# A change to a kernel

A Trainium2 kernel in raw Bass. Each change is traced through the code before it is run; then its result is given, and at the end why.

## The inputs

From the reference program:

~~~python
D_MODEL = 1024
BATCH = 1
SEQ = 512
DEPTH = 2
N_MIXERS = 2
N_NSA_LAYERS = (DEPTH + 1) // 2
N_HGRN_LAYERS = DEPTH // 2
NSA_HEADS = 16
NSA_KV_GROUPS = 4
NSA_GROUP_SIZE = NSA_HEADS // NSA_KV_GROUPS
NSA_HEAD_DIM = D_MODEL // NSA_HEADS
NSA_Q_DIM = NSA_HEADS * NSA_HEAD_DIM
NSA_KV_DIM = NSA_KV_GROUPS * NSA_HEAD_DIM
NSA_IN_DIM = NSA_Q_DIM + 6 * NSA_KV_DIM + 3 * NSA_HEADS
CMP_BLOCK = 32
CMP_STRIDE = 16
SEL_BLOCK = 64
N_SELECT = 8
WINDOW = 512
Q_BLOCK = 32
FORCED_SCORE = 1.0e4
REL_BUCKETS = 32
REL_MAX_DISTANCE = 1024
HGRN_EXPAND = 128
HGRN_HEADS = D_MODEL // HGRN_EXPAND
HGRN_KEY_DIM = HGRN_EXPAND
HGRN_VALUE_DIM = D_MODEL // HGRN_HEADS
HGRN_F_DIM = HGRN_HEADS * HGRN_KEY_DIM
HGRN_IN_DIM = 2 * HGRN_F_DIM + 2 * D_MODEL
HGRN_CHUNK = 32
MOE_GROUPS = 4
MOE_EXPERTS_PER_GROUP = 4
MOE_EXPERTS = MOE_GROUPS * MOE_EXPERTS_PER_GROUP
MOE_TOP_K = 2
MOE_FF = 512
MOE_ROW_BLOCK = 128
NORM_EPS = 1e-6
HEAD_DIM = 64
D_FF = 2752
A_HEADS = 6
A_WIDTH = 384
def setup_inputs(seed=0):
    out = dict(first_inputs(seed))
    for name, value in second_inputs(seed + 1).items():
        if name != "x":
            out[name + "_2"] = value
    return out
def setup_inputs(seed=0):
    import zlib
    import numpy as np
    out = dict(_drawn_inputs(seed))
    spreads = {}
    factors = {'norm_g': 3.33,
     'nsa_q_gain': 8.0,
     'nsa_k_gain': 8.0,
     'nsa_cmp_pe': 6.578,
     'hgrn_lower_bounds': 7.655,
     'hgrn_out_gain': 6.9,
     'ffn1_norm_2': 3.292,
     'rwkv_a0_2': 2.866,
     'rwkv_k_k_2': 8.0,
     'rwkv_k_a_2': 4.81,
     'rwkv_ln_w_2': 5.805,
     'rwkv_ln_b_2': 8.0,
     'rwkv_vres_mu_2': 44.427,
     'rwkv_v0_2': 67.989,
     'dsa_kv_norm_2': 8.0,
     'ffn2_norm_2': 4.671,
     'final_norm_2': 22.117}
    for name, (base, spread) in spreads.items():
        noise = np.random.default_rng([zlib.crc32(name.encode()), seed]).standard_normal(out[name].shape)
        drawn = base * np.exp(spread * noise) if base else spread * noise
        out[name] = jnp.asarray(drawn.astype(out[name].dtype))
    for name, factor in factors.items():
        out[name] = (out[name] * factor).astype(out[name].dtype)
    return out
~~~

## The kernel

This version passes the check below. Parts that the changes do not touch are left out, as marked.

~~~python
from contextlib import ExitStack
from itertools import chain
import numpy as np
import concourse.bass as bass
from concourse import mybir
ALU = mybir.AluOpType
ACT = mybir.ActivationFunctionType
F32 = mybir.dt.float32
F32R = mybir.dt.float32r
I32 = mybir.dt.int32
AX = mybir.AxisListType.X
NEG = -1.0e30
# ... lines 13 to 15 left out
SLOT = 4096
ARENA = 26240
AEND = ARENA - 2048
# ... lines 19 to 21 left out
NG = NB - TAIL
# ... lines 23 to 45 left out
class Signal:
# ... lines 47 to 51 left out
    def mark(self, *key):
        self.n += self.step
        if key:
            self.table[key] = self.n
        return self.sem, self.step
    def also(self, *key):
        self.table[key] = self.n
    def at(self, *key):
        return self.sem, self.table[key] if self.final else 0
# ... lines 61 to 63 left out
    def wait_ge(self, sem, value):
        if value > self.known.get(id(sem), 0):
            self.known[id(sem)] = value
            self.e.wait_ge(sem, value)
    def chain(self):
        self.wait_ge(self.sem, self.n)
class Count:
# ... lines 71 to 74 left out
    reciprocal = tensor_tensor_scan = copy_predicated = max = match_replace = tensor_tensor_reduce = op
# ... lines 76 to 83 left out
    def take(self, key, *ends):
        i = self.n % len(self.bufs)
        self.n += 1
        self.place[key], self.before_it[key], self.ends[i] = i, self.ends[i], ends
        return self.bufs[i]
    def buf(self, key):
        return self.bufs[self.place.get(key, 0)]
    def before(self, key):
        return [signal.at(*event) for signal, *event in self.before_it[key]]
# ... lines 93 to 95 left out
def by_halves(x):
    return x.rearrange("p (a b) -> p b a", a=2)
def by_pairs(x):
# ... lines 99 to 104 stand in the diff
            if f is not None and 0 <= t - s < n:
                f(t - s)
def steps(n, *stages):
    for t in range(n + len(stages) - 1):
        for s, f in enumerate(stages):
# ... lines 110 to 112 left out
def build(nc, T, out):
    ctx = ExitStack()
    with ctx:
        def sb(name, shape, dt=F32):
# ... lines 117 to 127 left out
        wbuf, wbuf_r = both("wbuf", SLOT)
# ... lines 129 to 148 left out
        bias_in = [Signal(sem(f"bias_in{i}"), 16) for i in range(2)]
# ... lines 150 to 159 left out
        def ring(bufs):
            rings.append(Ring(bufs))
            return rings[-1]
# ... lines 163 to 169 left out
            def take(self, key, *ends):
                return all_banks.take((self.stage, key), *ends)
            def buf(self, key):
                return all_banks.buf((self.stage, key))
            def before(self, key):
                return all_banks.before((self.stage, key))
# ... lines 176 to 188 left out
            def f(self, *shape, of=arena):
                n = int(np.prod(shape))
                assert self.at + n <= self.end, (self.at, n, self.end)
                ap = of[:, self.at:self.at + n]
                self.at += n
                if len(shape) == 2:
                    ap = ap.rearrange("p (a b) -> p a b", a=shape[0])
                if len(shape) == 3:
                    ap = ap.rearrange("p (a b c) -> p a b c", a=shape[0], b=shape[1])
                return ap
        def sm(name, a=0, b=None):
            o, w = SOFF[name]
            return small[:, o + a:o + (w if b is None else b)]
# ... lines 202 to 204 left out
        ident, ones, blk = cn("ident"), cn("ones"), cn("blk")
# ... lines 206 to 243 left out
        def cut_hi(a, c, i):
# ... lines 245 to 254 left out
        def cut_lo(v, c, i):
            c, i = cut_at(c, i)
            if c is None:
                return
            j, off, w = c.pieces[i]
            src, _ = slots.buf((c.name, "job", j))
            hi, lo = pairs.buf((c.name, i))
            dve.wait_ge(*act.at(c.name, "hi", i))
            v.tensor_tensor(lo[:, 0:w], src[:, off:off + w], hi[:, 0:w].bitcast(F32), ALU.subtract) \
                .then_inc(*dve.mark(c.name, "lo", i))
        def lin3_pe(p, c, ps, pieces, name, count, rh, rl, end, kt=8, ready=None, first=0, stacked=False):
# ... lines 266 to 307 left out
        def tok3_pe(p, c, ps, pieces, name, width, rh, rl, end, ready=None):
# ... lines 309 to 341 left out
        def rms_act(a, name, ps, m, dst, bias=None, split=False):
# ... lines 343 to 357 left out
        def rms_dve(v, name, m, dst, gain, bias=None, lo=None):
# ... lines 359 to 535 left out
        ar = Arena()
        Rb = ar.f(16, 512)
        pre.slices = [(arena[:, 4096 + i * SLOT:4096 + (i + 1) * SLOT], weights_in[NSLOT + i]) for i in range(4)]
        ar = Arena(20480)
# ... lines 540 to 543 left out
        pre.ps = Banks("pre")
        pre.cuts = None
# ... lines 546 to 632 left out
                v.tensor_copy(pre.rrow[0:16, hf * 320:hf * 320 + 320], pre.ps.buf(("row", hf))[0:16, 0:320]) \
                    .then_inc(*dve.mark("pre", "row", hf))
        nsa = Stage("nsa")
        ar = Arena()
        ar.at = 8192
        nsa.hl = Arena().r(8, 512)
        nsa.q = ar.f(8, 512)
# ... lines 640 to 646 stand in the diff
        mark = ar.at
        nsa.kcf, nsa.vcf = ar.f(1056), ar.f(1056)
        nsa.kc, nsa.vc = (x[:, 0:1024].rearrange("p (a b) -> p a b", a=2) for x in (nsa.kcf, nsa.vcf))
        nsa.raw = [[ar.f(512), ar.f(512)] for _ in range(2)]
        nsa.cuts = Cuts("nsa", [tiles_job(T["nsa"][i]) for i in range(4)]
                        + [tiles_job(T["nsa"][5][:, 0:1024], n=1), rows_job(T["nsa"][4], 512)])
        nsa.ps = Banks("nsa")
        def bias_skew(s, side):
            sp.wait_ge(*bias_row_out.at("all"))
            s.dma_start(bass.AP(skew.tensor, 8 * side * 82048, [[82048, 8], [641, 128], [1, 640]]),
                        bass.AP(rdram.tensor, 8 * side * 640, [[640, 8], [0, 128], [1, 640]])).then_inc(*skewed[side].mark("all"))
        def bias_load(s, side):
            sp.wait_ge(*skewed[side].at("all"))
            s.dma_start(Rb[:, 8 - 8 * side:16 - 8 * side, :],
                        bass.AP(skew.tensor, 8 * side * 82048 + 127, [[640, 128], [82048, 8], [1, 512]])) \
                .then_inc(*bias_in[side].mark("all"))
# ... lines 663 to 665 left out
        def nsa_proj_sp(s):
            fetch_job(s, nsa.cuts, 2)
            sp.wait_ge(*dve.at("pre", "row", 1))
            s.dma_start(rdram, pre.rrow[0:16, :]).then_inc(*bias_row_out.mark("all"))
# ... lines 670 to 680 left out
        def nsa_proj_pe(p):
# ... lines 682 to 709 left out
            for side, buf in enumerate((nsa.kcf, nsa.vcf)):
# ... lines 711 to 716 left out
                pe.wait_ge(*act.at("nsa", "raw", 3))
# ... lines 718 to 725 left out
                p.transpose(bank[:, 0:65], nsa.raw[0][0][0:65, 0:128], ident[0:65, 0:65]) \
                    .then_inc(*pe.mark("nsa", "cmp turned", side))
            for aa in range(2):
                bank = nsa.ps.take(("kcmp", aa), (act, "nsa", "kcmp", aa))
                for e in nsa.ps.before(("kcmp", aa)):
                    pe.wait_ge(*e)
                pe.wait_ge(*act.at("nsa", "hid", 1, 1))
                p.matmul(bank[:, 0:31], sm("w2k"), nsa.hid[:, aa, 0:31], start=True, stop=True, skip_group_check=True) \
                    .then_inc(*pe.mark("nsa", "kcmp", aa))
                group_pe(p, ("nsa", "cnorm", aa), nsa.ps, blk, nsa.raw[aa][0][:, 0:31])
# ... lines 736 to 743 stand in the diff
                cut_hi(a, c, 2 * i + 3)
                cut_hi(a, c, 2 * i + 4)
                act.wait_ge(*pe.at("nsa", "raw", i))
                a.activation(in_halves((nsa.kc if i < 2 else nsa.vc)[:, i % 2, :]), by_pairs(nsa.ps.buf(("nsa", "raw", i))),
                             ACT.Copy).then_inc(*act.mark("nsa", "raw", i))
            def squares(i):
                sq, bank = in_halves(nsa.raw[i % 2][0]), by_pairs(nsa.ps.buf(("nsa", "proj", i, 0)))
# ... lines 751 to 753 left out
                else:
                    a.activation(in_halves(nsa_norm(i)[0]), bank, ACT.Identity, scale=nsa_norm(i)[1]).then_inc(*act.mark())
# ... lines 756 to 758 left out
            def root(i):
# ... lines 760 to 766 left out
                else:
                    act.wait_ge(*pe.at("nsa", "q sums", i))
                    a.activation(nsa.qr[:, i - 4].rearrange("p a b -> p (a b)"), nsa.ps.buf(("q sums", i))[:, 0:8], ACT.Sqrt,
                                 bias=qeps).then_inc(*act.mark("nsa", "q root", i))
# ... lines 771 to 786 left out
            for side in range(2):
                for aa in range(2):
                    act.wait_ge(*dve.at("nsa", "pev", side))
                    a.activation(nsa.hid[:, side * 2 + aa, 0:31],
                                 nsa.ps.buf(("cmp turned", side))[:, aa * 32:aa * 32 + 31], ACT.Silu,
                                 bias=nsa.pev[:, side:side + 1]).then_inc(*act.mark("nsa", "hid", side, aa))
            for aa in range(2):
                sq, rs = nsa.raw[aa]
                act.wait_ge(*pe.at("nsa", "kcmp", aa))
                a.activation(nsa.kcmp[:, aa, 0:31], nsa.ps.buf(("kcmp", aa))[:, 0:31], ACT.Copy) \
                    .then_inc(*act.mark("nsa", "kcmp", aa))
                act.chain()
                act.wait_ge(*pe.at("nsa", "cmp turned", 1))
                act.wait_ge(*pe.at("nsa", "q sums", 11))
                act.wait_ge(*dve.at("nsa", "norm", 3, "normed"))
                group_act(a, ("nsa", "cnorm", aa), nsa.ps, nsa.kcmp[:, aa, 0:31], sq[:, 0:31], rs[:, 0:31], 64)
        def nsa_proj_dve(v):
            c = nsa.cuts
# ... lines 805 to 810 stand in the diff
            pre_row_dve(v)
            def norm(i):
                dst, gain = nsa_norm(i)
                group_dve(v, ("nsa", "norm", i), dst, dst, nsa.raw[i % 2][1], gain)
            for i in range(12):
                cut_lo(v, c, 2 * i + 11)
                cut_lo(v, c, 2 * i + 12)
# ... lines 818 to 821 left out
            dve.wait_ge(*pe.at("nsa", "gates turned"))
            v.tensor_copy(nsa.gate, nsa.ps.buf("gates")[:, 0:192].rearrange("p (a b) -> p a b", a=4)) \
                .then_inc(*dve.mark("nsa", "gates"))
# ... lines 825 to 828 left out
                v.tensor_copy(nsa.vt[:, t4, :], nsa.ps.buf(("nsa", "v", t4))).then_inc(*dve.mark("nsa", "v", t4))
            for side in range(2):
                dve.wait_ge(*pe.at("nsa", "cmp1", side))
                if side:
                    dve.wait_ge(*pe.at("nsa", "cmp turned", 0))
                v.tensor_copy(nsa.raw[0][0][0:65, 0:128], nsa.ps.buf(("cmp1", side))[0:65, 0:128]) \
                    .then_inc(*dve.mark("nsa", "row", side))
                dve.wait_ge(*pe.at("nsa", "cmp turned", side))
                v.tensor_copy(nsa.pev[:, side:side + 1], nsa.ps.buf(("cmp turned", side))[:, 64:65]) \
                    .then_inc(*dve.mark("nsa", "pev", side))
# ... lines 839 to 847 stand in the diff
            dve.chain()
# ... lines 849 to 858 stand in the diff
        att.out = banks(7)
        att.lo = arena_r[:, 8192:12288].rearrange("p (k t) -> p k t", k=8)
        halves = (slice(0, 64), slice(64, 128))
        def att_head(tile, half):
# ... lines 863 to 1077 stand in the diff
            m.cuts = Cuts(name, [tiles_job(x) for x in srcs])
            m.ps = resid_bank
            return m
        def res_pe(p, m, moe):
            pe.also("edge", m.name)
# ... lines 1083 to 1270 left out
        def moe_pe(p, m):
# ... lines 1272 to 1322 left out
            def index():
                bank = m.rps.take("index", (dve, n, "index"))
                for e in m.rps.before("index"):
                    pe.wait_ge(*e)
                pe.wait_ge(*dve.at(n, "one hot"))
                for i in range(8):
                    t = p.matmul(bank[:, 0:NB + 1], m.Lt[:, i, :], m.Rt[:, i, :], start=i == 0, stop=i == 7,
                                 skip_group_check=True)
                t.then_inc(*pe.mark(n, "index"))
# ... lines 1332 to 1349 left out
            def up(b):
                xh, xl = m.xh[b % 2], m.xl[b % 2]
                for side, end in ((0, (act, n, "silu", b)), (1, (dve, n, "gated", b))):
# ... lines 1353 to 1355 left out
                    for j in range(4):
# ... lines 1357 to 1361 left out
                        for u in range(2):
                            k, cs = 2 * j + u, slice(u * 512, u * 512 + 512)
                            ks = slice(k * 128, k * 128 + 128)
# ... lines 1365 to 1368 left out
            def down(b):
# ... lines 1370 to 1375 left out
                for k in range(4):
# ... lines 1377 to 1380 left out
                    ks = slice(k * 128, k * 128 + 128)
# ... lines 1382 to 1397 left out
            def put(i, hf, dt):
                o, ks, hs = dt % 2 * 256, slice(dt * 128, dt * 128 + 128), slice(hf * 256, hf * 256 + 256)
# ... lines 1400 to 1468 left out
        def moe_act(a, m, norm=None, cuts=None):
# ... lines 1470 to 1486 left out
            for t4 in range(1, 4):
                for hf in range(2):
                    act.wait_ge(*pe.at(n, "row", t4, hf))
                    a.activation(m.rows[:, t4, hf * 512:hf * 512 + 512], m.rps.buf((t4, hf)), ACT.Copy,
                                 scale=m.rs[:, t4:t4 + 1]).then_inc(*act.mark(n, "row", t4, hf))
# ... lines 1492 to 1527 left out
            def y_hi(b):
# ... lines 1529 to 1531 left out
                for hf in range(2):
                    a.activation(m.yh[b - NG][:, hf * 512:hf * 512 + 512], ps.buf(("y", b, hf)), ACT.Copy,
                                 scale=m.share[:, b - NG:b - NG + 1]).then_inc(*act.mark(n, "y hi", b, hf))
# ... lines 1535 to 1842 left out
        ar = Arena()
# ... lines 1844 to 1846 left out
        hg.raw = Arena(2560).f(1024)
        ar = Arena(4 * 4096)
        hg.R0, hg.rows = ar.f(2, 8, 128), ar.f(2, 8, 128)
        hg.spans = Arena(5 * 4096).r(1024)
        ar = Arena(5 * 4096 + 1024)
        hg.places = ar.f(320)
        hg.after, hg.diag1 = hg.places[:, 0:128], hg.places[:, 288:320]
# ... lines 1854 to 1858 left out
        ar = Arena(ARENA - 4096)
# ... lines 1860 to 1862 left out
        hg.cuts = Cuts("hgrn", [rows_job(T["hgrn"][i], 512) for i in range(4)]
                       + [tiles_job(T["hgrn"][4 + i]) for i in range(4)])
        hg.ps = Banks("hgrn")
# ... lines 1866 to 1870 left out
        hg.cuts.next = hg.out
# ... lines 1872 to 2278 left out
            def output(h):
                act.wait_ge(*pe.at("hgrn", "o", h))
                a.activation(hg.q[:, h, :], hg.o.buf(h), ACT.Copy).then_inc(*act.mark("hgrn", "o", h))
                if h > 4:
                    act.wait_ge(*pe.at("hgrn", "spread", min(2 * h - 9, 3)))
                if h:
                    act.wait_ge(*pe.at("hgrn", "sums", h - 1))
                a.activation(hg.sq, hg.o.buf(h), ACT.Square).then_inc(*act.mark("hgrn", "sq", h))
# ... lines 2287 to 3162 left out
            def turn(u):
                h, qt = m.units[u]
                pb = m.Pb.buf(u)
                bank = ps.take(("dsa turned", u), (act, n, "dsa turned", u))
                for e in ps.before(("dsa turned", u)):
                    pe.wait_ge(*e)
                pe.wait_ge(*dve.at(n, "dsa scaled", u))
                for k in range(qt + 1):
                    t = p.transpose(bank[:, k * 128:k * 128 + 128], pb[:, k * 128:k * 128 + 128], ident)
                t.then_inc(*pe.mark(n, "dsa turned", u))
# ... lines 3173 to 3208 left out
            def exps(u):
                latents(u)
                w = (m.units[u][1] + 1) * 128
                pb, c = m.Pb.buf(u), m.st[u % 4]
                act.wait_ge(*dve.at(n, "masked", u))
                a.activation(pb[:, 0:w], pb[:, 0:w], ACT.Exp, scale=-1.0, bias=c[:, 0:1], accum_out=c[:, 4:5]) \
                    .then_inc(*act.mark(n, "dsa exp", u))
            def turn(u):
                w = (m.units[u][1] + 1) * 128
                pt = m.PT.take(u, (pe, n, "dsa values", u))
                for e in m.PT.before(u):
                    act.wait_ge(*e)
                act.wait_ge(*pe.at(n, "dsa turned", u))
                a.activation(pt[:, 0:w], ps.buf(("dsa turned", u))[:, 0:w], ACT.Copy).then_inc(*act.mark(n, "dsa turned", u))
            def values(u):
                h, qt = m.units[u]
                if qt == 3:
                    act.wait_ge(*pe.at(n, "dsa values", u))
                    if h > 1:
                        act.wait_ge(*pe.at(n, "dsa out", h // 2 - 1))
                    a.activation(m.olat[h % 2], m.ops.buf(("olat", h)), ACT.Copy).then_inc(*act.mark(n, "olat", h))
# ... lines 3230 to 3250 left out
            def scale(u):
                w = (m.units[u][1] + 1) * 128
                pb, c = m.Pb.buf(u), m.st[u % 4]
                dve.wait_ge(*act.at(n, "dsa exp", u))
                v.reciprocal(c[:, 4:5], c[:, 4:5]).then_inc(*dve.mark())
                dve.chain()
                v.tensor_scalar(pb[:, 0:w], pb[:, 0:w], c[:, 4:5], None, ALU.mult).then_inc(*dve.mark(n, "dsa scaled", u))
# ... lines 3258 to 3264 left out
            def take(key, *end):
                bank = ps.take(key, *end)
                for e in ps.before(key):
                    pe.wait_ge(*e)
                return bank
# ... lines 3270 to 3444 left out
            def take(what, end):
                bank = [m.cps.take((what, i, r), end(r)) for r in range(2)]
                for r in range(2):
                    for e in m.cps.before((what, i, r)):
                        pe.wait_ge(*e)
                return bank
# ... lines 3451 to 3574 left out
            def take(key, *end):
                bank = ps.take(key, *end)
                for e in ps.before(key):
                    pe.wait_ge(*e)
                return bank
# ... lines 3580 to 3671 left out
        PARTS = [(j, ks, t) for j in range(2) for ks in ((4, 5, 6, 7), (3, 0, 1, 2)) for t in range(4)]
# ... lines 3673 to 3841 left out
        fin.ps = Banks("fin")
# ... lines 3843 to 4064 left out
    out["nsa"] = np.concatenate([_tiles(w[:, cols], 4),
                                 _halved(_rows(np.concatenate([w[:, 1792:2048], w[:, 2304:2560]], axis=1))),
                                 _tiles(_pad(w[:, 2560:2608], 512), 4)], axis=0)
# ... lines 4068 to 4099 left out
        extra = a["rwkv_vres_w_in_2"][0] if l else np.zeros((1024, 16), f)
# ... lines 4101 to 4153 left out
~~~

## The check

Each version is built for the chip and then run in the instruction-level simulator with its race detector on. The run must end, and the outputs must be finite and agree with the reference within bounds. A version can fail by a data race, a semaphore race, a deadlock, NaN or inf, wrong values, a read of memory that it has not written, or a refusal by the build. The simulator fills memory that was never written with NaN and refuses most reads of bytes that still belong to an earlier tile.

## Change 1, to the kernel above

~~~diff
--- before.py
+++ after.py
@@ -99,6 +99,8 @@
     return x.rearrange("p (b a) -> p a b", a=2)
 def in_halves(x):
     return x.rearrange("p (a b) -> p a b", a=2)
+def by_branch(x):
+    return x.rearrange("p (b h w) -> p b h w", b=2, h=2)
 def pipeline(n, *stages):
     for t in range(n + len(stages) - 1):
         for s, f in enumerate(stages):
@@ -640,7 +642,7 @@
         nsa.ks, nsa.kw = ar.f(2, 512), ar.f(2, 512)
         nsa.vt = ar.f(4, 512)
         nsa.gate = ar.f(4, 48)
-        nsa.kcmp, nsa.vcmp = ar.f(2, 32), ar.f(2, 128)
+        nsa.kcmp, nsa.vcmp = ar.f(2, 32), ar.f(2, 4, 64)
         nsa.hid = ar.f(4, 32)
         nsa.pev = ar.f(2)
         nsa.qr, nsa.qs, nsa.qneg = ar.f(8, 4, 2), ar.f(8, 4, 2), ar.f(8, 4, 2)
@@ -736,8 +738,11 @@
                 bank = nsa.ps.take(("vcmp", aa), (dve, "nsa", "vcmp", aa))
                 for e in nsa.ps.before(("vcmp", aa)):
                     pe.wait_ge(*e)
-                p.matmul(bank[0:31, 0:128], nsa.hid[:, 2 + aa, 0:31], sm("w2v"), start=True, stop=True,
-                         skip_group_check=True).then_inc(*pe.mark("nsa", "vcmp", aa))
+                for z in range(4):
+                    half = z % 2
+                    t = p.matmul(bank[32 * z:32 * z + 31, 0:64], nsa.hid[:, 2 + aa, 0:31], sm("w2v", half * 64, half * 64 + 64),
+                                 start=True, stop=True, skip_group_check=True)
+                t.then_inc(*pe.mark("nsa", "vcmp", aa))
         def nsa_proj_act(a):
             c = nsa.cuts
             for i in range(4):
@@ -805,6 +810,7 @@
             dve.wait_ge(*inputs_in.at("all"))
             for buf, of in ((nsa.kcf, "pe_k"), (nsa.vcf, "pe_v")):
                 v.tensor_copy(buf[:, 1024:1056], sm(of)).then_inc(*dve.mark())
+            v.memset(nsa.vcmp, 0.0).then_inc(*dve.mark("nsa", "vcmp zero"))
             for i in range(4):
                 cut_lo(v, c, 2 * i + 3)
                 cut_lo(v, c, 2 * i + 4)
@@ -839,9 +845,12 @@
             for aa in range(2):
                 kc0 = nsa.kcmp[:, aa, 0:31]
                 group_dve(v, ("nsa", "cnorm", aa), kc0, kc0, nsa.raw[aa][1][:, 0:31], sm("k_gain", 0, 1))
+                dve.wait_ge(*dve.at("nsa", "vcmp zero"))
                 dve.wait_ge(*pe.at("nsa", "vcmp", aa))
-                v.tensor_copy(nsa.vcmp[0:31, aa, :], nsa.ps.buf(("vcmp", aa))[0:31, 0:128]) \
-                    .then_inc(*dve.mark("nsa", "vcmp", aa))
+                for z in range(4):
+                    zs = slice(32 * z, 32 * z + 31)
+                    v.tensor_copy(nsa.vcmp[zs, aa, z, :], nsa.ps.buf(("vcmp", aa))[zs, 0:64]) \
+                        .then_inc(*dve.mark("nsa", "vcmp", aa))
             dve.wait_ge(*act.at("nsa", "q root", 11))
             x, y, z = (x.rearrange("p a b c -> p (a b c)") for x in (nsa.qr, nsa.qs, nsa.qneg))
             v.reciprocal(y, x).then_inc(*dve.mark())
@@ -849,10 +858,11 @@
             v.tensor_scalar(z, y, -1.0, None, ALU.mult).then_inc(*dve.mark("nsa", "q factor"))
         ar.at = mark
         att = Stage("att")
-        att.scores = ring([ar.f(2, 512) for _ in range(4)])
-        att.turned = ring([ar.f(2, 512) for _ in range(3)])
-        att.st = [ar.f(24) for _ in range(5)]
-        att.units = [u for tile in range(8) for u in [(tile, 0, 0)] + [(tile, b, qt) for qt in range(4) for b in (1, 2)]]
+        att.units = [(tile, qt) for tile in range(8) for qt in range(4)]
+        att.raw, att.cmp = wbuf[:, 2048:2304], wbuf[:, 3840:4096]
+        att.rows = [by_branch(x) for x in (wbuf[:, 2304:2816], wbuf[:, 2816:3840], ar.f(1536), ar.f(2048))]
+        att.turned = [ar.f(1536), ar.f(2048)]
+        att.st = [ar.f(24) for _ in range(4)]
         att.rooted = [wbuf[:, i * 1024:i * 1024 + 1024].rearrange("p (a b) -> p a b", a=2) for i in range(2)]
         att.ps = banks(0, 1, 2, 3, 4, 5)
         att.ada = banks(6)
@@ -863,215 +873,286 @@
             return 4 * (2 * (tile // 4) + half) + tile % 4
         def att_bias(tile, half):
             return Rb[:, (att_head(tile, half) + 8) % 16, :]
-        def att_last(i):
-            return att.units.index((i // 4, 2, i % 4))
         def att_gates(tile, b):
             h = att_head(tile, 0)
             return nsa.gate[:, :, h * 3 + b:h * 3 + b + 13:12]
+        def att_banks(qt):
+            return [(0, half) for half in range(2)] if qt < 2 else [(b, half) for b in (1, 2) for half in range(2)]
+        def att_part(kind, u, b, half):
+            qt = att.units[u][1]
+            w = (qt + 1) * 128
+            if qt < 2:
+                return att.ps.buf((kind, u, 0, half))[:, (b - 1) * w:b * w]
+            return att.ps.buf((kind, u, b, half))[:, 0:w]
+        def att_turned(u):
+            qt = att.units[u][1]
+            n = 4 * (qt + 1) * 128
+            return by_branch(att.turned[qt % 2][:, 0:n] if qt else att.turned[0][:, 256:256 + n])
         def att_pe(p):
             edge(pe, "att")
             extra = ada_pe(p, att.ada, late)
             def scores(u):
-                tile, b, qt = att.units[u]
-                bank = [att.ps.take(("scores", u, half), (dve, "att", "biased", u, half)) for half in range(2)]
-                for half in range(2):
-                    for e in att.ps.before(("scores", u, half)):
-                        pe.wait_ge(*e)
-                if b == 0:
+                tile, qt = att.units[u]
+                w = (qt + 1) * 128
+                for b, half in att_banks(qt):
+                    att.ps.take(("scores", u, b, half), (dve, "att", "read", u, b, half))
+                for b in (1, 2):
+                    keys = nsa.ks if b == 1 else nsa.kw
+                    for half, rows in enumerate(halves):
+                        for e in att.ps.before(("scores", u, b if qt > 1 else 0, half)):
+                            pe.wait_ge(*e)
+                        t = p.matmul(att_part("scores", u, b, half), nsa.q[rows, tile, qt * 128:qt * 128 + 128],
+                                     keys[rows, tile // 4, 0:w], start=True, stop=True, skip_group_check=True)
+                    if qt:
+                        t.then_inc(*pe.mark("att", "scores", u, b))
+                if qt == 0:
                     for t4 in range(4):
                         for half, rows in enumerate(halves):
-                            t = p.matmul(bank[half][:, t4 * 32:t4 * 32 + 31], nsa.q[rows, tile, t4 * 128:t4 * 128 + 128],
-                                         nsa.kcmp[rows, tile // 4, 0:31], start=True, stop=True, skip_group_check=True)
-                else:
-                    w, keys = (qt + 1) * 128, nsa.ks if b == 1 else nsa.kw
-                    for half, rows in enumerate(halves):
-                        t = p.matmul(bank[half][:, 0:w], nsa.q[rows, tile, qt * 128:qt * 128 + 128],
-                                     keys[rows, tile // 4, 0:w], start=True, stop=True, skip_group_check=True)
-                t.then_inc(*pe.mark("att", "scores", u))
+                            t = p.matmul(att.ps.buf(("scores", u, 0, half))[:, 256 + t4 * 32:287 + t4 * 32],
+                                         nsa.q[rows, tile, t4 * 128:t4 * 128 + 128], nsa.kcmp[rows, tile // 4, 0:31],
+                                         start=True, stop=True, skip_group_check=True)
+                    t.then_inc(*pe.mark("att", "scores", u, 2))
             def turn(u):
-                tile, b, qt = att.units[u]
-                bank = [att.ps.take(("turned", u, half), (act, "att", "turned", u, half)) for half in range(2)]
-                pb = att.scores.buf(u)
-                for half in range(2):
-                    for e in att.ps.before(("turned", u, half)):
+                tile, qt = att.units[u]
+                pb = att.rows[qt]
+                for b, half in att_banks(qt):
+                    bank = att.ps.take(("turned", u, b, half), (act, "att", "turned", u, b, half))
+                    for e in att.ps.before(("turned", u, b, half)):
                         pe.wait_ge(*e)
-                    pe.wait_ge(*dve.at("att", "scaled", u, half))
-                    for k in range(4 if b == 0 else qt + 1):
-                        o = bank[half][:, k * 128:k * 128 + 128]
-                        if b == 0:
-                            c = k * 64 + half * 32
-                            t = p.transpose(o[0:31, :], pb[:, 0, c:c + 31], ident)
-                        else:
-                            t = p.transpose(o, pb[:, half, k * 128:k * 128 + 128], ident)
-                    t.then_inc(*pe.mark("att", "turned", u, half))
+                    for at in (b,) if b else (1, 2):
+                        pe.wait_ge(*dve.at("att", "scaled", u, at, half))
+                        for k in range(qt + 1):
+                            ks = slice(k * 128, k * 128 + 128)
+                            t = p.transpose(att_part("turned", u, at, half)[:, ks], pb[:, at - 1, half, ks], ident)
+                    t.then_inc(*pe.mark("att", "turned", u, b, half))
+                if qt == 0:
+                    bank = att.ps.take(("turned", u, "cmp"), (act, "att", "turned", u, "cmp"))
+                    for e in att.ps.before(("turned", u, "cmp")):
+                        pe.wait_ge(*e)
+                    pe.wait_ge(*dve.at("att", "scaled", u, "cmp"))
+                    for k in range(2):
+                        ks = slice(k * 128, k * 128 + 128)
+                        t = p.transpose(bank[:, ks], att.cmp[:, ks], ident)
+                    t.then_inc(*pe.mark("att", "turned", u, "cmp"))
             def values(u):
-                tile, b, qt = att.units[u]
-                if b == 0:
+                tile, qt = att.units[u]
+                if qt == 0:
                     att.out.take(tile, (dve, "att", "o lo", tile))
                     for e in att.out.before(tile):
                         pe.wait_ge(*e)
-                o, pt = att.out.buf(tile), att.turned.buf(u)
-                pe.wait_ge(*act.at("att", "turned", u, 1))
-                for k in range(1 if b == 0 else qt + 1):
-                    for half, rows in enumerate(halves):
-                        if b == 0:
-                            t = p.matmul(o[rows, :], nsa.vcmp[0:31, tile // 4, half * 64:half * 64 + 64], pt[0:31, half, :],
-                                         start=True, stop=False, skip_group_check=True)
-                        else:
+                o, pt = att.out.buf(tile), att_turned(u)
+                if qt == 0:
+                    pe.wait_ge(*act.at("att", "turned", u, "cmp"))
+                    for t4 in range(4):
+                        for half, rows in enumerate(halves):
+                            p.matmul(o[rows, t4 * 128:t4 * 128 + 128], nsa.vcmp[:, tile // 4, t4 % 2 * 2 + half, :],
+                                     att.turned[0][:, t4 // 2 * 128:t4 // 2 * 128 + 128], start=t4 == 0, stop=False,
+                                     skip_group_check=True)
+                for b in (1, 2):
+                    pe.wait_ge(*act.at("att", "turned", u, b if qt > 1 else 0, 1))
+                    for k in range(qt + 1):
+                        for half, rows in enumerate(halves):
                             off = (b - 1) * 256 + (2 * (tile // 4) + half) * 64
                             t = p.matmul(o[rows, qt * 128:qt * 128 + 128], nsa.vt[:, k, off:off + 64],
-                                         pt[:, half, k * 128:k * 128 + 128], start=False, stop=b == 2 and k == qt,
+                                         pt[:, b - 1, half, k * 128:k * 128 + 128], start=False, stop=b == 2 and k == qt,
                                          skip_group_check=True)
                 t.then_inc(*pe.mark("att", "values", u))
-            def extra_scores(u):
-                scores(u)
-                if u == 2:
+            n = len(att.units)
+            for s in range(n + 3):
+                if s < n:
+                    scores(s)
+                if s == 1:
                     next(extra)
-                if u == 3:
+                elif s == 2:
                     for _ in range(3):
                         next(extra)
-            def extra_values(u):
-                next(extra, None)
-                values(u)
-            pipeline(len(att.units), extra_scores, None, None, turn, None, extra_values)
+                if 0 <= s - 2 < n:
+                    turn(s - 2)
+                if 0 <= s - 3:
+                    next(extra, None)
+                    next(extra, None)
+                    values(s - 3)
             for _ in extra:
                 pass
         def att_act(a, cuts):
             edge(act, "att")
             extra = ada_act(a, att.ada, late)
-            def exps(u):
-                tile, b, qt = att.units[u]
-                pb, c = att.scores.buf(u), att.st[u % 5]
-                if b == 0:
-                    act.wait_ge(*dve.at("att", "top", u))
-                    a.activation(pb[:, 0, 0:256], pb[:, 0, 0:256], ACT.Exp).then_inc(*act.mark("att", "exp", u))
-                else:
-                    w = (qt + 1) * 128
-                    for half in range(2):
-                        act.wait_ge(*dve.at("att", "biased", u, half))
-                        a.activation(pb[:, half, 0:w], pb[:, half, 0:w], ACT.Exp, scale=-1.0, bias=c[:, half:half + 1],
-                                     accum_out=c[:, 8 + half:9 + half]).then_inc(*act.mark("att", "exp", u))
-            def turn(u):
-                tile, b, qt = att.units[u]
-                pt = att.turned.take(u, (pe, "att", "values", u))
-                for e in att.turned.before(u):
-                    act.wait_ge(*e)
-                r, w = (31, 512) if b == 0 else (128, (qt + 1) * 128)
+            def exps(u, b):
+                qt = att.units[u][1]
+                pb, c = att.rows[qt][:, b - 1], att.st[qt]
                 for half in range(2):
-                    act.wait_ge(*pe.at("att", "turned", u, half))
-                    a.activation(pt[0:r, half, 0:w], att.ps.buf(("turned", u, half))[0:r, 0:w], ACT.Copy) \
-                        .then_inc(*act.mark("att", "turned", u, half))
-            def values(u):
-                tile, b, qt = att.units[u]
-                if b == 2 and qt == 3:
+                    i = 2 * (b - 1) + half
+                    act.wait_ge(*dve.at("att", "biased", u, b, half))
+                    a.activation(pb[:, half], pb[:, half], ACT.Exp, scale=-1.0, bias=c[:, i:i + 1],
+                                 accum_out=c[:, 4 + i:5 + i]).then_inc(*act.mark("att", "exp", u))
+            def cmp_exps(u):
+                act.wait_ge(*dve.at("att", "top", u))
+                a.activation(att.cmp, att.cmp, ACT.Exp).then_inc(*act.mark("att", "exp", u))
+            def turn(u, b):
+                qt = att.units[u][1]
+                pt = att_turned(u)
+                if u > 1:
+                    act.wait_ge(*pe.at("att", "values", u - 2))
+                for half in range(2):
+                    act.wait_ge(*pe.at("att", "turned", u, b, half))
+                    if b:
+                        out, bank = pt[:, b - 1, half], att_part("turned", u, b, half)
+                    else:
+                        w = (qt + 1) * 128
+                        out = pt[:, :, half]
+                        bank = att.ps.buf(("turned", u, 0, half))[:, 0:2 * w].rearrange("p (b w) -> p b w", b=2)
+                    a.activation(out, bank, ACT.Copy).then_inc(*act.mark("att", "turned", u, b, half))
+            def cmp_turn(u):
+                act.wait_ge(*pe.at("att", "turned", u, "cmp"))
+                a.activation(att.turned[0][:, 0:256], att.ps.buf(("turned", u, "cmp"))[:, 0:256], ACT.Copy) \
+                    .then_inc(*act.mark("att", "turned", u, "cmp"))
+            def output(u):
+                tile, qt = att.units[u]
+                if qt == 3:
                     act.wait_ge(*pe.at("att", "values", u))
                     a.activation(hTr[:, tile, :], att.out.buf(tile), ACT.Copy).then_inc(*act.mark("att", "o hi", tile))
-                if tile == 7 and b == 2 and qt < 3:
-                    if qt == 2:
-                        act.wait_ge(*dve.at("att", "biased", att_last(30), 1))
-                    cut_hi(a, cuts, qt)
-            def extra_values(u):
-                values(u)
-                for _ in range(1 if u else 5):
-                    next(extra, None)
-            pipeline(len(att.units), None, exps, None, None, turn, None, extra_values)
+            n = len(att.units)
+            for s in range(n + 4):
+                t = s - 2
+                if 0 <= s - 4:
+                    output(s - 4)
+                if s < n:
+                    exps(s, 1)
+                if 0 <= t < n:
+                    turn(t, 0 if att.units[t][1] < 2 else 1)
+                if s < n:
+                    exps(s, 2)
+                    if att.units[s][1] == 0:
+                        cmp_exps(s)
+                if 0 <= t < n:
+                    if att.units[t][1] < 2:
+                        if att.units[t][1] == 0:
+                            cmp_turn(t)
+                    else:
+                        turn(t, 2)
+                if s == n:
+                    act.wait_ge(*pe.at("att", "turned", n - 3, 0, 1))
+                    cut_hi(a, cuts, 0)
+                    cut_hi(a, cuts, 1)
+                elif s == n + 1:
+                    act.wait_ge(*dve.at("att", "biased", n - 2, 2, 1))
+                    cut_hi(a, cuts, 2)
+                if 0 <= s - 3 < n:
+                    for _ in range(2 if s > 3 else 6):
+                        next(extra, None)
             for _ in extra:
                 pass
         def att_dve(v, cuts):
             edge(dve, "att")
             extra = ada_dve(v, att.ada, late)
-            def bias(u):
-                tile, b, qt = att.units[u]
-                c = att.st[u % 5]
-                pb = att.scores.take(u, (pe, "att", "turned", u, 1))
-                for e in att.scores.before(u):
-                    dve.wait_ge(*e)
-                if b == 0:
-                    dve.wait_ge(*bias_in[tile // 4].at("all"))
-                    v.memset(pb[:, 0, 0:256], NEG).then_inc(*dve.mark())
-                    dve.chain()
-                    dve.wait_ge(*pe.at("att", "scores", u))
-                    for half in range(2):
-                        bank = att.ps.buf(("scores", u, half))
-                        for t4 in range(4):
-                            w, m0 = 7 + 8 * t4, 415 - 128 * t4
-                            i = t4 * 64 + half * 32
-                            v.scalar_tensor_tensor(out=pb[:, 0, i:i + w], in0=bank[:, t4 * 32:t4 * 32 + w],
-                                                   scalar=nsa.qs[:, tile, t4, half:half + 1],
-                                                   in1=att_bias(tile, half)[:, m0:m0 + 16 * w - 15:16], op0=ALU.mult,
-                                                   op1=ALU.add).then_inc(*dve.mark("att", "biased", u, half))
-                    dve.chain()
-                    v.tensor_reduce(c[:, 0:8], pb[:, 0, 0:256].rearrange("p (a b) -> p a b", a=8)[:, :, 0:31], AX, ALU.max) \
+            v.memset(att.raw, NEG).then_inc(*dve.mark("att", "masked"))
+            def bias(u, b):
+                tile, qt = att.units[u]
+                pb, c = att.rows[qt][:, b - 1], att.st[qt]
+                w = (qt + 1) * 128
+                dve.wait_ge(*pe.at("att", "scores", u, b if qt else 2))
+                if u > 3:
+                    dve.wait_ge(*pe.at("att", "turned", u - 4, b if qt > 1 else 0, 1))
+                for half in range(2):
+                    dve.wait_ge(*pool.at("att", "rooted", u, half))
+                    i = 2 * (b - 1) + half
+                    v.tensor_tensor_reduce(pb[:, half], att_part("scores", u, b, half), att.rooted[qt % 2][:, half, 0:w],
+                                           nsa.qneg[:, tile, qt, half:half + 1], 3.0e38, ALU.add, ALU.min, c[:, i:i + 1]) \
+                        .then_inc(*dve.mark("att", "biased", u, b, half))
+                    if qt and (qt > 1 or b == 2):
+                        dve.also("att", "read", u, b if qt > 1 else 0, half)
+            def cmp_bias(u):
+                tile = att.units[u][0]
+                c = att.st[0]
+                dve.wait_ge(*bias_in[tile // 4].at("all"))
+                if u:
+                    dve.wait_ge(*pe.at("att", "turned", u - 4, "cmp"))
+                    dve.wait_ge(*dve.at("att", "top", u - 4))
+                else:
+                    dve.wait_ge(*dve.at("att", "masked"))
+                for half in range(2):
+                    bank = att.ps.buf(("scores", u, 0, half))
+                    for t4 in range(4):
+                        w, m0 = 7 + 8 * t4, 415 - 128 * t4
+                        i = t4 * 64 + half * 32
+                        v.scalar_tensor_tensor(out=att.raw[:, i:i + w], in0=bank[:, 256 + t4 * 32:256 + t4 * 32 + w],
+                                               scalar=nsa.qs[:, tile, t4, half:half + 1],
+                                               in1=att_bias(tile, half)[:, m0:m0 + 16 * w - 15:16], op0=ALU.mult,
+                                               op1=ALU.add).then_inc(*dve.mark("att", "read", u, 0, half))
+                dve.chain()
+                v.tensor_reduce(c[:, 16:24], att.raw.rearrange("p (a b) -> p a b", a=8)[:, :, 0:31], AX, ALU.max) \
+                    .then_inc(*dve.mark())
+                dve.chain()
+                v.tensor_scalar(c[:, 16:24], c[:, 16:24], -1.0e20, None, ALU.max).then_inc(*dve.mark())
+                dve.chain()
+                v.tensor_tensor(att.cmp.rearrange("p (a b) -> p a b", a=8), att.raw.rearrange("p (a b) -> p a b", a=8),
+                                c[:, 16:24].unsqueeze(2).to_broadcast([128, 8, 32]), ALU.subtract) \
+                    .then_inc(*dve.mark("att", "top", u))
+            def scale(u):
+                tile, qt = att.units[u]
+                pb, c = att.rows[qt], att.st[qt]
+                dve.wait_ge(*act.at("att", "exp", u))
+                n = 8 if qt else 16
+                if qt == 0:
+                    v.tensor_reduce(c[:, 8:16], att.cmp.rearrange("p (a b) -> p a b", a=8), AX, ALU.add) \
                         .then_inc(*dve.mark())
                     dve.chain()
-                    v.tensor_scalar(c[:, 0:8], c[:, 0:8], -1.0e20, None, ALU.max).then_inc(*dve.mark())
-                    dve.chain()
-                    x = pb[:, 0, 0:256].rearrange("p (a b) -> p a b", a=8)
-                    v.tensor_tensor(x, x, c[:, 0:8].unsqueeze(2).to_broadcast([128, 8, 32]), ALU.subtract) \
-                        .then_inc(*dve.mark("att", "top", u))
-                else:
-                    w = (qt + 1) * 128
-                    dve.wait_ge(*pe.at("att", "scores", u))
+                v.tensor_scalar(c[:, 4:n], c[:, 4:n], 1e-30, None, ALU.max).then_inc(*dve.mark())
+                dve.chain()
+                v.reciprocal(c[:, 4:n], c[:, 4:n]).then_inc(*dve.mark())
+                dve.chain()
+                for b in (1, 2):
+                    gates = att_gates(tile, b)[:, qt, :]
                     for half in range(2):
-                        dve.wait_ge(*pool.at("att", "rooted", tile * 4 + qt, half))
-                        v.tensor_tensor_reduce(pb[:, half, 0:w], att.ps.buf(("scores", u, half))[:, 0:w],
-                                               att.rooted[qt % 2][:, half, 0:w], nsa.qneg[:, tile, qt, half:half + 1],
-                                               3.0e38, ALU.add, ALU.min, c[:, half:half + 1]) \
-                            .then_inc(*dve.mark("att", "biased", u, half))
-            def scale(u):
-                tile, b, qt = att.units[u]
-                pb, c = att.scores.buf(u), att.st[u % 5]
-                dve.wait_ge(*act.at("att", "exp", u))
-                n = 8 if b == 0 else 2
-                if b == 0:
-                    v.tensor_reduce(c[:, 8:16], pb[:, 0, 0:256].rearrange("p (a b) -> p a b", a=8), AX, ALU.add) \
-                        .then_inc(*dve.mark())
-                    dve.chain()
-                v.tensor_scalar(c[:, 8:8 + n], c[:, 8:8 + n], 1e-30, None, ALU.max).then_inc(*dve.mark())
-                dve.chain()
-                v.reciprocal(c[:, 8:8 + n], c[:, 8:8 + n]).then_inc(*dve.mark())
-                dve.chain()
-                if b == 0:
+                        i = 4 + 2 * (b - 1) + half
+                        v.tensor_scalar(pb[:, b - 1, half], pb[:, b - 1, half], c[:, i:i + 1], gates[:, half:half + 1],
+                                        ALU.mult, ALU.mult).then_inc(*dve.mark("att", "scaled", u, b, half))
+                if qt == 0:
                     g = c[:, 8:16].rearrange("p (a b) -> p a b", a=4)
                     v.tensor_tensor(g, g, att_gates(tile, 0), ALU.mult).then_inc(*dve.mark())
                     dve.chain()
-                    pv = pb[:, 0, 0:256].rearrange("p (a b) -> p a b", a=8)[:, :, 0:31]
+                    pv = att.cmp.rearrange("p (a b) -> p a b", a=8)[:, :, 0:31]
                     v.tensor_tensor(pv, pv, c[:, 8:16].unsqueeze(2).to_broadcast([128, 8, 31]), ALU.mult) \
-                        .then_inc(*dve.mark())
-                    for half in range(2):
-                        dve.also("att", "scaled", u, half)
-                else:
-                    w, gates = (qt + 1) * 128, att_gates(tile, b)[:, qt, :]
-                    for half in range(2):
-                        v.tensor_scalar(pb[:, half, 0:w], pb[:, half, 0:w], c[:, 8 + half:9 + half], gates[:, half:half + 1],
-                                        ALU.mult, ALU.mult).then_inc(*dve.mark("att", "scaled", u, half))
-            def values(u):
-                tile, b, qt = att.units[u]
-                if b == 2 and qt == 3:
+                        .then_inc(*dve.mark("att", "scaled", u, "cmp"))
+            def output(u):
+                tile, qt = att.units[u]
+                if qt == 3:
                     dve.wait_ge(*act.at("att", "o hi", tile))
                     v.tensor_tensor(att.lo[:, tile, :], att.out.buf(tile), hTr[:, tile, :].bitcast(F32), ALU.subtract) \
                         .then_inc(*dve.mark("att", "o lo", tile))
-                if tile == 7 and b == 2 and qt < 3:
-                    cut_lo(v, cuts, qt)
-            def extra_values(u):
-                values(u)
-                for _ in range(1 if u else 5):
-                    next(extra, None)
-            pipeline(len(att.units), None, bias, scale, None, None, None, extra_values)
+            n = len(att.units)
+            for s in range(n + 4):
+                if s < n:
+                    bias(s, 1)
+                if 0 <= s - 4:
+                    output(s - 4)
+                if s < n:
+                    bias(s, 2)
+                    if att.units[s][1] == 0:
+                        cmp_bias(s)
+                if 0 <= s - 1 < n:
+                    scale(s - 1)
+                if s == n:
+                    cut_lo(v, cuts, 0)
+                    cut_lo(v, cuts, 1)
+                elif s == n + 1:
+                    cut_lo(v, cuts, 2)
+                if 0 <= s - 3 < n:
+                    for _ in range(2 if s > 3 else 6):
+                        next(extra, None)
             for _ in extra:
                 pass
         def att_pool(g):
             edge(pool, "att")
-            for i in range(32):
-                tile, qt = i // 4, i % 4
+            for u, (tile, qt) in enumerate(att.units):
                 pool.wait_ge(*bias_in[tile // 4].at("all"))
                 pool.wait_ge(*act.at("nsa", "q root", tile + 4))
-                if i > 1:
-                    pool.wait_ge(*dve.at("att", "biased", att_last(i - 2), 1))
+                if u > 1:
+                    pool.wait_ge(*dve.at("att", "biased", u - 2, 2, 1))
                 for half in range(2):
                     g.tensor_scalar(att.rooted[qt % 2][:, half, 0:(qt + 1) * 128], att_bias(tile, half)[:, 384 - qt * 128:512],
                                     nsa.qr[:, tile, qt, half:half + 1], None, ALU.mult) \
-                        .then_inc(*pool.mark("att", "rooted", i, half))
+                        .then_inc(*pool.mark("att", "rooted", u, half))
         def res_plan(name, srcs, resid_bank):
             m = Stage(name)
             m.hi, m.lo = hTr, att.lo
~~~

### Trace

1. Hunks in order.
- `by_branch`: a view [p, b=2, h=2, w].
- `nsa.vcmp` becomes (2, 4, 64): 512 floats instead of 256.
- vcmp matmuls: four, into PSUM partitions 32z..32z+30, columns 0:64.
- A VectorE memset of `nsa.vcmp`, mark "vcmp zero"; four copies into `nsa.vcmp[zs, aa, z, :]`.
- Units become 32 (tile, qt). The rings go. `att.raw`, `att.cmp`, `att.rows[0..1]` lie in `wbuf[2048:4096]`; `rows[2..3]` and two `att.turned` lie in the arena.
- `att_pe`, `att_act`, `att_dve` get hand-made schedules over six banks of `att.ps`; `att_pool` waits on "biased" u-2.

2. Space. The old arena use after `mark` was 4096+3072+120 = 7288 floats; the new is 1536+2048+1536+2048+96 = 7264, plus 256 for vcmp. With `mark` at 16898 plus the omitted start, growth is 232 floats against ARENA 26240. In `wbuf`: rooted 0:2048, raw 2048:2304, rows[0] 2304:2816 (w=128), rows[1] 2816:3840 (w=256), cmp 3840:4096 = SLOT. The pieces are disjoint. `turned[0]` holds qt0 at 256:768 and qt2 at 0:1536; `turned[1]` holds 1024 or 2048.

3. vcmp. Outputs start at partitions 0, 32, 64, 96. The Trainium skill, TensorE: Matmul & The Clock Gate, makes the output's start partition the column tile at these values, and says matmuls complete in program order, so the mark on the last covers all four. Block z holds value half z%2 on partitions 32z..32z+30 and zeros elsewhere. `dve.wait_ge(*dve.at("nsa", "vcmp zero"))` orders memset before copies.

4. Compressed values. `att.cmp` column t4*64+half*32+n; the transpose of chunk k puts t4=2k+j on partition j*64+half*32+n, so z = 2j+half, equal to `t4 % 2 * 2 + half`, and chunk `t4 // 2`. For t4=3, half=1: z=3, columns 128:256. Column 31 of each group is NEG in raw, Exp gives 0, and the vcmp row is 0. `start=t4 == 0` fires once per half on different quadrants, clearing the bits of the bank; t4=1..3 overwrite, and the later matmuls add. The arithmetic holds.

5. Bank ring, numbered by take, six slots. scores0: 0,1. scores1: 2,3. scores2: 4,5,6,7 (6,7 wait on "read" 0,0,half). turn0: 8,9,10 (read of scores1; read 2,1,0). scores3: 11-14 (read 2,1,1; read 2,2,0; read 2,2,1; ACT turned 0,0,0). turn1: 15,16. scores4: 17,18 (read 3,1,half). turn2: 19-22, where 21 follows 15. scores5: 23,24. turn3: 25-28. scores6: 29-32: 29,30 wait read of scores5, 31,32 wait ACT turned 3,b=1. Each tile takes 12+13 = 25 banks. Every waited key is marked: `dve.also` for qt=1 at b=2 and for qt>1, `cmp_bias` for qt=0.

6. Can these waits close a cycle? scores3 b=2 needs ACT turn(0,0), which at s=2 follows exps(2,1), needing bias(2,1) and PE scores(2,1), all earlier. turn2 at s=4 needs scale(2) (DVE s=3) and ACT turn(1,0) (s=3). turn3 take 25 needs ACT turn(2,1) at s=4, after exps(4,1); bias(4,1) needs scores4, issued before turn2. Take 27 needs ACT turn(2,2), after cmp_exps(4); cmp_bias(4) needs PE turned 0 "cmp" from s=2. values(4) at PE s=7 needs "o lo" 0: DVE output(3) at s=7 comes after bias(7,1), which needs only scores(7,1). But scores(7) b=2 takes slots whose predecessors are read 6,2,1 and ACT turned 4,0,0, both from s=6. ACT output(3) at s=7 needs values(3), PE s=6. No cycle shows; the interplay with `extra` lies in omitted lines.

7. `att.rows`. bias(u,b) overwrites rows[qt] after `pe.at("att", "turned", u - 4, b if qt > 1 else 0, 1)`. For u=6, b=1 that is the transpose of (1,1), which follows (1,0) in PE order. Exp follows "biased", scale follows the last "exp" u mark (the table keeps the final one, after cmp_exps for qt=0), transposes follow "scaled". Closed at each link.

8. `att.st[qt]`. bias(u) writes c[0:4], last read by ACT exps(u-4), which precede "scaled" and PE turned u-4. ACT writes c[4:8] after "biased" u,b,half. For qt>1, exps(u,1) writes c[4:6] only, last read by scaled(u-4,1,half), covered by turned(u-4,1,1). For qt=0, c[8:16] is rewritten in scale(4); its last reader is scaled(0,"cmp"), and cmp_bias(4) waits `pe.at("att", "turned", u - 4, "cmp")`, which follows it. In scale(0), `g` reads c[8:16] after the chain behind the reciprocal. c[16:24] and `att.raw` are guarded by the wait on "top" u-4.

9. `att.turned`. turn(u,b) waits values(u-2), the last reader of the same buffer. cmp_turn(t) has no such wait, yet turn(t,0) precedes it in the same step on ACT and waits values(t-2). For t=4, values(2) read turned[0][0:1536], and it follows values(0). turn(2,1) overwrites 0:768 after values(0), which waited on ACT turned "cmp", itself later than both qt0 copies on the counting semaphore. Ordered.

10. Bank reads by two engines. A scores bank is read by DVE only after its mark; for qt=0 bias waits mark (u,2), set after the cmp matmuls; for qt=1, bias(u,1) waits `pe.at("att", "scores", u, b if qt else 2)` = mark (1,1). For qt=1 `att_part` puts b=1 at columns 0:256 and b=2 at 256:512 of the same bank ("scores", u, 0, half). Mark (u,1) fires after the two b=1 matmuls. PE then issues the b=2 matmuls at once: their `before` waits are the same keys, already met. DVE's bias(1,1) reads columns 0:256 of banks 2 and 3 while PE may write columns 256:512 of them, all 128 partitions. Does any line delay either side? DVE also waits `pool.at("att", "rooted", u, half)`; pool(1) waits only bias_in and q root, and later pool(u) waits biased u-2, nothing after scores(u,2). Earlier DVE knowledge at bias(1,1): scores (0,2) only. At u=5, bias(5,1) waits turned(1,0,1), from PE s=3, before scores5. No wait links DVE's read to mark (u,2), and none links PE's b=2 write to that read. The Trainium skill, PSUM — Partial Sum Buffer, states that two engines on one bank and quadrant collide even on disjoint columns. This is an unordered PSUM bank conflict, first at u=1 and again at every qt=1 unit.

11. Remaining places. Turned banks for qt<2 carry one mark after both branches, and ACT waits for it. The tail: `cut_hi` 0 and 1 wait turned(29,0,1), after the last use of rows[1], rows[0], raw and cmp; `cut_hi` 2 waits biased(30,2,1), the last read of rooted[0]. Which `wbuf` bytes the cuts write, and what `edge` orders before `v.memset(att.raw, NEG)`, is in omitted lines.

12. Weighing. Space, indices and accumulation flags close, and no cycle of waits shows. The one open fault is step 10: the missing order between PE's b=2 scores matmul and DVE's b=1 read in a shared bank is present on every schedule, from unit 1. The data columns are disjoint, so a report depends on bank-level detection, which the check names. The forecast is a PSUM bank conflict reported as a data race.

Verdict before the run: it fails with a data race (chance of passing: 24 in 100).

### Result

The version failed with a data race.

~~~text
PsumBankConflict: PSUM bank conflict (core 0): DVE READ(ps2) and the earlier PE WRITE(ps2) both use PSUM bank 2, partitions 0-31, and nothing orders them: the earlier instruction is PE instruction #683 and engine DVE is only synchronized with PE instructions through #682.
Prior Instruction I-1981 :  PE Matmult out=[dt.float32@ps2_set+256:[[512, 128], [1, 256]]] in=[dt.float32@arena_set+13312:[[26240, 64], [1, 256]], dt.float32@arena_set+8320:[[26240, 64], [1, 128]]] start_tensor_calc=True stop_tensor_calc=True tile_size=(64, 128) tile_position=(0, 0) 
Current Instruction I-29623 : DVE TENSOR_TENSOR_REDUCE_ADD_MIN wait:S[pool_done]>=3 out=[dt.float32@wbuf_set+2816:[[4096, 128], [1, 256]], dt.float32@arena_set+24666:[[26240, 128], [1, 1]]] in=[dt.float32@ps2_set:[[512, 128], [1, 256]], dt.float32@wbuf_set+1024:[[4096, 128], [1, 256]], 300000000000000000000000000000000000000, dt.float32@arena_set+17412:[[26240, 128], [1, 1]]] isa_opcode=174 verify=True op_name=TENSOR_TENSOR_REDUCE_ADD_MIN rd1_en=True subdim=0 shape=CustomDveShape.TTSS imm2=0.0 row=1 perf_max=0 stateful=False 
~~~

## Trying a fix

Step 10 found this fault: PE #683 is unit 1's b=2, half 0 matmul into `ps2_set+256`, while DVE's b=1 read of `ps2_set` is synchronized only through #682. DVE must await mark (u,2) whenever both branches share a bank; delaying its read keeps the matmuls batched.

~~~diff
--- before.py
+++ after.py
@@ -1051,5 +1051,5 @@
                 pb, c = att.rows[qt][:, b - 1], att.st[qt]
                 w = (qt + 1) * 128
-                dve.wait_ge(*pe.at("att", "scores", u, b if qt else 2))
+                dve.wait_ge(*pe.at("att", "scores", u, b if qt > 1 else 2))
                 if u > 3:
                     dve.wait_ge(*pe.at("att", "turned", u - 4, b if qt > 1 else 0, 1))
~~~

For qt=1 both DVE reads now follow all four score matmuls, and the bank's next writer still waits on the read marked at b=2. No wait for DVE stands between the two branches' matmuls, so no cycle is added. Units with qt>1 use separate banks; turned banks already carry one final mark. Counts and space are unchanged. The remaining risk is a later fault that the early stop hid, in the left-out `edge`, cut or `extra` lines. Chance of passing: 82 in 100.

The patched version passed the check.

The pass confirms that waiting for mark (u,2) orders both shared-bank reads in the simulator; the patched version was not run on a chip. It cures the fault, and the packed banks and batched matmuls stay. Given up is only the overlap of the b=1 read with the b=2 matmuls at qt=1. Its (u,1) mark there now has no printed waiter, which is harmless.

## Why change 1 failed

The deciding rule is in the Trainium skill, PSUM — Partial Sum Buffer: two engines must not use one bank and quadrant at once, even on disjoint columns. Before the change each branch took its own banks, marked after their last write. On a chip, accesses that overlap in time would give `PSUM_COLLISION`, status 1004, and mostly wrong data for the reader (not run on a chip).

The trace in hindsight. Step 10 decided it, with the right unit, bank and pair; its repeat at later qt=1 units was not reached by the failing run.

Step 2 is false in "`mark` at 16898 plus the omitted start": the start `ar.at = 8192` is printed and `mark` is 17474. The growth of 232 is right.

Step 6 is false in "bias(7,1), which needs only scores(7,1)": it also waits "turned" (3,1,1) and "rooted" (7,half).

Step 12 is false in "bank-level detection, which the check names": the check names a race detector and data races, not banks. That the detector works by bank is known only from the message.

Steps 6 and 11 left doubts on left-out lines (`extra`, `edge`, the cuts' `wbuf` bytes). The patched version passes, which settles those doubts for the simulator only.

To carry over. When a change packs two matmul outputs into column ranges of one PSUM bank, check that each VectorE or ScalarE read of that bank is ordered against every matmul that writes the same bank and quadrant, not only those of its own columns. The read may wait for the mark after the last of them, as here, or a later matmul may wait for the read. Where the read does the waiting, test the wait's condition against the packing condition for every index, here `if qt` against `qt < 2`.
